# A change to a kernel

A Trainium2 kernel in raw Bass. Each change is traced through the code before it is run; then its result is given, and at the end why.

## The inputs

From the reference program:

~~~python
D_MODEL = 1024
BATCH = 1
SEQ = 256
DEPTH = 2
N_MIXERS = 2
N_A = (DEPTH + 1) // 2
N_B = DEPTH // 2
D_RNN = D_MODEL
RG_BLOCKS = 4
RG_BLOCK = D_RNN // RG_BLOCKS
RG_CONV = 4
RG_C = 8.0
GLA_HEADS = 4
GLA_DK = D_MODEL // 2 // GLA_HEADS
GLA_DV = D_MODEL // GLA_HEADS
GLA_RANK = 16
GLA_TAU = 16.0
GLA_CHUNK = 64
GLA_QK = GLA_HEADS * GLA_DK
GLA_IN = 2 * GLA_QK + 2 * D_MODEL + GLA_RANK
D_FF = ((8 * D_MODEL // 3 + 127) // 128) * 128
FFN_CONV = 3
EPS = 1e-6
DEPTH_2 = 4
N_MIXERS_2 = 3
HEAD_DIM = 64
N_HEADS = D_MODEL // HEAD_DIM
MIX_WIDTH = N_HEADS * HEAD_DIM
ROT_DIM = HEAD_DIM // 4
ROPE_THETA = 500000.0
Q_BLOCK = 128
IDX_HEADS = 8
IDX_DIM = 64
IDX_ROT = IDX_DIM // 4
TOPK_MAX = 256
DSA_BLOCK = 32
FOX_HEADS = N_HEADS
MLA_HEADS = N_HEADS
MLA_NOPE = 64
MLA_ROPE = 32
MLA_V = 64
Q_LORA = 384
KV_LORA = 256
D_FF_2 = 2816
ALPHA = (2.0 * DEPTH_2) ** 0.25
BETA = (8.0 * DEPTH_2) ** -0.25
LN_EPS = 1e-5
RMS_EPS = 1e-6
N_DSA = (DEPTH_2 + 2) // 3
def setup_inputs(seed=0):
    out = dict(first_inputs(seed))
    for name, value in second_inputs(seed + 1).items():
        if name != "x":
            out[name + "_2"] = value
    return out
def setup_inputs(seed=0):
    import zlib
    import numpy as np
    out = dict(_drawn_inputs(seed))
    spreads = {}
    factors = {'ffn_conv_b': 5.353,
     'rg_conv_b': 3.688,
     'rg_ba': 8.0,
     'rg_bx': 8.0,
     'gla_b_alpha': 8.0,
     'mla_q_norm_g_2': 8.0,
     'mla_kv_norm_g_2': 8.0}
    for name, (base, spread) in spreads.items():
        noise = np.random.default_rng([zlib.crc32(name.encode()), seed]).standard_normal(out[name].shape)
        drawn = base * np.exp(spread * noise) if base else spread * noise
        out[name] = __import__('jax').numpy.asarray(drawn.astype(out[name].dtype))
    for name, factor in factors.items():
        out[name] = (out[name] * factor).astype(out[name].dtype)
    return out
~~~

## The kernel

This version passes the check below. Parts that the changes do not touch are left out, as marked.

~~~python
from contextlib import ExitStack
import numpy as np
import concourse.bass as bass
from concourse import mybir
F32 = mybir.dt.float32
F32R = mybir.dt.float32r
I32 = mybir.dt.int32
ALU = mybir.AluOpType
ACT = mybir.ActivationFunctionType
AXX = mybir.AxisListType.X
P = 128
D = 1024
# ... lines 13 to 22 left out
def offsets(items):
    at, out = 0, {}
# ... lines 25 to 69 left out
UNITS = stage_units()
FIRST = [sum(len(s) for s in UNITS[:n]) for n in range(len(UNITS) + 1)]
NU = FIRST[-1]
class Events:
    def __init__(self):
        self.count, self.at, self.final = {}, {}, False
    def up(self, sem, *names, by=1):
        n = self.count[sem.num] = self.count.get(sem.num, 0) + by
        for name in names:
            assert not self.final or self.at[name] == (sem, n), name
            self.at[name] = (sem, n)
        return sem, by
    def on(self, *name):
        return self.at[name] if self.final else self.at.get(name, (None, 0))
    def now(self, sem):
        return sem, self.count.get(sem.num, 0)
class Blank:
    def then_inc(self, sem, by):
        return self
# ... lines 89 to 93 left out
class Queue:
    def __init__(self, e):
        self.e, self.seen = e, {}
    def wait_ge(self, sem, value):
        if value and value > self.seen.get(sem.num, 0):
            self.seen[sem.num] = value
            self.e.wait_ge(sem, value)
def background():
    pieces, taken = {}, {}
# ... lines 103 to 106 left out
    after = [FIRST[1] + 6 + 3 * i + j for i in range(8) for j in (0, 0, 0, 0, 2, 2)]
    after += [FIRST[3] + 3 + 3 * i for i in range(8)]
    for n, h in enumerate(after, 24):
        pieces.setdefault(h, []).append(n)
        if n >= 72:
            loads.setdefault(FIRST[3] + 4 if n < 75 else after[n - 27] + 6, []).append(n)
        v, half = 2 + n // 8, n // 4 % 2
        if n % 4 == 3 and v not in (8, 9, 10):
            if n >= 72:
                sums.setdefault(h + 2, []).append((v, half))
            elif (h - FIRST[1]) % 3:
                sums.setdefault(h + 2, []).append((v, half))
                taken.setdefault(h + 3, []).append((v, half))
# ... lines 120 to 126 stand in the diff
    return pieces, sums, taken, loads, 24 + len(after)
def program(nc, W, A2, xin, pvd, cnd, normg, adab, lng, lnb, glag, out):
    ctx = ExitStack()
    with ctx:
        def sb(name, shape, dt=F32):
            return ctx.enter_context(nc.sbuf_tensor(name, shape, dt))
        def sem(name):
            return ctx.enter_context(nc.semaphore(name))
# ... lines 135 to 165 left out
        acc = ctx.enter_context(nc.psum_tensor("acc", [P, 4, 512], F32))
        cbs = ctx.enter_context(nc.psum_tensor("cb", [P, 2, 512], F32))
        cb = [cbs[:, i, :] for i in range(2)]
        mbs = ctx.enter_context(nc.psum_tensor("mb", [P, 2, 512], F32))
        mb = [mbs[:, i, :] for i in range(2)]
        s_mm, s_hi, s_lo = sem("s_mm"), sem("s_hi"), sem("s_lo")
        s_ac, s_dv, s_po = sem("s_ac"), sem("s_dv"), sem("s_po")
# ... lines 173 to 176 left out
        s_pv, s_c0, s_c1, s_cm, s_adr, s_x, s_gl, s_out = (
            sem(f"s_{n}") for n in ("pv", "c0", "c1", "cm", "adr", "x", "gl", "out"))
        ev = Events()
        up, on, now = ev.up, ev.on, ev.now
# ... lines 181 to 197 left out
        def c3(ap, a):
            return ap.rearrange("p (a b) -> p a b", a=a)
        def arena(*sizes):
            at, outs = 0, []
            for n in sizes:
                outs.append(AR[:, at:at + n])
                at += n
            return outs
        def acc_t(t):
            return acc[:, 2 * t:2 * t + 2, :].rearrange("p a b -> p (a b)")
# ... lines 208 to 211 left out
        pieces, sums, taken, loads, npieces = background()
# ... lines 213 to 228 left out
        def psum(bank):
            kind, i = bank
            return acc[:, i, :] if kind == "acc" else cb[i] if kind == "cb" else mb[i]
# ... lines 232 to 234 left out
        def view(key):
            return psum(where[key])
        rg_xc, rg_rr, rg_ig, rg_aa = (c3(v, 8) for v in arena(2048, 2048, 2048, 2048))
        rg_conv = [cb[j % 2] for j in range(4)]
# ... lines 239 to 247 stand in the diff
        LEVELS = (128, 64, 32, 16, 8, 4, 2, 1)
        def score_tiles(b):
            return [(0, 1)] if b == 128 else [(0, 0), (1, 1)]
        def halves(ap, b):
            return ap.rearrange("p (n two b) -> p n two b", two=2, b=b)
        d_q, d_k, d_ix, d_kd, d_qT, d_kT, d_wk, d_scr = arena(2048, 2048, 1168, 256, 2048, 2048, 512, 3072)
# ... lines 254 to 257 left out
        f_q, f_k, f_c, f_l, f_e, f_cq, f_scr, f_p = arena(2048, 2048, 256, 256, 256, 32, 2048, 6144)
# ... lines 259 to 271 left out
        f_PT, at = [], 0
        for t, _ in by_head:
# ... lines 274 to 298 left out
        def tail(name):
            S, W, T = (lambda *a: [("step", i) for i in a]), (lambda *a: [("weigh", i) for i in a]), lambda t, g: [("turn", t, g)]
# ... lines 301 to 303 left out
            if name == "mla":
                return (W(0, 1, 2, 3) + S(9) + W(4, 5, 6, 7) + T(0, 0) + T(0, 1),
                        S(10) + S(11) + S(12) + W(8, 9) + S(13) + S(14) + W(10, 11) + S(15) + W(12, 13) + T(1, 0) + S(17)
                        + W(14, 15) + T(1, 1))
            return (S(11) + W(4, 5, 6, 7) + T(0, 0) + T(0, 1),
                    S(12) + S(13) + W(8, 9) + S(14) + S(15) + W(10, 11) + S(17) + W(12, 13) + T(1, 0) + W(14, 15) + T(1, 1))
# ... lines 310 to 316 stand in the diff
                ring[kind] ^= kind == "cb" or block[0] >= FIRST[4]
                return kind, i
            def claim(at, key):
                if at in held:
                    q.wait_ge(*on("free", held[at]))
                held[at], where[key] = key, at
                return psum(at)
            def unit():
                h = block[0]
                block[0] += 1
                q.wait_ge(*on("hi", h))
                q.wait_ge(*on("lo", h))
                return h, whi[h % NH], wlo[h % NH]
# ... lines 330 to 332 left out
            def turn(b, t):
                src = turned_from(b)
                for half in range(2):
                    to = claim(("acc", 2 * t + half), ("turn", b, t, half))
                    q.wait_ge(*(on("normed", b, t, half) if b == 0 else on("normed", b, t)))
                    for j in range(4):
# ... lines 339 to 346 stand in the diff
            def hook(h):
                for v, half in sums.get(h, ()):
                    vector_sum(v, half)
            def chan(key, at, b, beside=None, every=0):
                h, wh, wl = unit()
                to = claim(at, key)
# ... lines 353 to 410 left out
            def rows_units(kss, lh, ll, ready, key, first=False, last=False, width=1024, between=None, beside=None,
# ... lines 412 to 417 left out
                for t in range(2):
                    tk = slice(t * 128, t * 128 + 128)
# ... lines 420 to 467 left out
            def ffn(n):
# ... lines 469 to 471 left out
                for t in range(2):
                    tk = slice(t * 128, t * 128 + 128)
# ... lines 474 to 533 left out
            def rglru(n):
# ... lines 535 to 553 left out
                for i in range(2):
                    held["acc", i], held["cb", i] = ("input", 0), ("input", 1)
                hook(h0)
                hook(h1)
                for j in range(4):
                    chan(("gel", j), ("acc", 3 - j % 2), n)
                def ready(t, k):
                    q.wait_ge(*on("yh", k // 2))
                    q.wait_ge(*on("yl", k // 2))
                out_units(n, lambda k: rg_xh[:, k, :], lambda k: rg_xl[:, k, :], ready)
            def gla(n):
                h, wh, wl = unit()
# ... lines 566 to 571 stand in the diff
                        turned_ready(n, t, k // 4)
                        for m, (a, y) in enumerate(((wh, hTh), (wh, hTl), (wl, hTh))):
                            ins = pe.matmul(to[:, tk], a[:, k * 128:k * 128 + 128], y[:, k, tk],
                                            start=k == 0 and m == 0, stop=k == 7 and m == 2)
                ins.then_inc(*up(s_mm, ("full", ("za",))))
                for hp in range(2):
                    to = claim(bank("cb"), ("zp", hp))
                    q.wait_ge(*on("zh"))
                    q.wait_ge(*on("zl"))
                    for j in range(2):
                        w = slice(1024 + (2 * hp + j) * 128, 1024 + (2 * hp + j) * 128 + 128)
                        for m, (a, y) in enumerate(((wh, g_zh), (wh, g_zl), (wl, g_zh))):
# ... lines 584 to 596 stand in the diff
                            ins = pe.matmul(to[:, hd * 128:hd * 128 + 128], a4[:, hd, tk * 128:tk * 128 + 128],
                                            b4[:, hd, tq * 128:tq * 128 + 128], start=True, stop=True)
                        ins.then_inc(*up(s_mm, ("full", ("sc", b, tk))))
# ... lines 600 to 607 stand in the diff
                        q.wait_ge(*on("attn"))
                        q.wait_ge(*on("gv", 1))
                        for j in range(2):
                            hd = 2 * hp + j
                            for kt in range(t + 1):
                                lhs = g_AT4[:, t, hd, :] if kt == t else g_AO3[:, hd, :]
# ... lines 614 to 619 stand in the diff
                    for j in range(4):
                        i = 4 * half + j
                        ins = pe.transpose(to[:, j * 128:j * 128 + 128], z[:, t, i * 128:i * 128 + 128], ident)
                    ins.then_inc(*up(s_mm, ("full", ("gy", t, half))))
                def beside_rows():
# ... lines 625 to 639 stand in the diff
            def scores_of(name, parts, kind, ready):
                to = [claim(bank(kind), (name, "s", i)) for i in parts]
                for i in parts:
                    ready(i)
# ... lines 644 to 665 left out
            def turn_share(name, i):
# ... lines 667 to 669 left out
                q.wait_ge(*on(name, "exp", i))
# ... lines 671 to 673 left out
            def weigh(name, i):
                t, h0 = order[name][i]
                g = h0 // 8
                at, key = ("acc", 2 * t + g), (name, "o", t, g)
# ... lines 678 to 694 left out
            def step(name, s, kind, ready):
                scores, turns = steps(name)[s]
# ... lines 697 to 919 left out
            for u in range(0, NADA, 2):
                q.wait_ge(*on("raw", u))
                for k in (u, u + 1):
                    for half in range(2):
                        c0 = (k % 2) * 1024 + half * 512
# ... lines 925 to 945 left out
        def scalar_program(q):
            ac = q.e
# ... lines 948 to 960 left out
            def copy(to, src, *names, scale=1.0):
                ac.activation(to, src, ACT.Copy, scale=scale).then_inc(*up(s_ac, *names))
# ... lines 963 to 968 left out
            def norm(b, t):
                _, _, scale = mods[b]
# ... lines 971 to 1017 left out
            def unit(h):
                highs(h + NH)
# ... lines 1020 to 1024 left out
            def ffn(n):
# ... lines 1026 to 1040 left out
                def taps(p, i, key, to):
                    w, bias = "fw%d" % (n // 2), "fb%d" % (n // 2)
                    c0 = (22 if i else 0) + 2 * p
# ... lines 1044 to 1076 left out
                        taps(1, 0, ("up", n, 1, 0), tmp(0, 1))
# ... lines 1078 to 1083 left out
                        taps(p, 0, ("up", n, p, 0), tmp(0, p % 2))
# ... lines 1085 to 1098 left out
                        taps(p, 1, ("up", n, p, 1), tmp(2, p % 2))
# ... lines 1100 to 1112 left out
            def rglru(n):
# ... lines 1114 to 1116 left out
                for j in range(4):
# ... lines 1118 to 1120 left out
                    for i in range(2):
                        c = 2 * j + i
                        ac.activation(rg_xc[:, c, :], p3[:, i, :], ACT.Identity, bias=pvc("rgb", c),
                                      scale=pvc("rgw", 24 + c)).then_inc(*up(s_ac, ("rgtap", j, i)))
# ... lines 1125 to 1129 left out
                for g in range(4):
                    for w2, bias in enumerate(("ba", "bx")):
                        key = ("gate", g, w2)
                        q.wait_ge(*on("full", key))
                        for jc in range(2):
                            c = 2 * g + jc
                            src = view(key)[:, jc * 256:jc * 256 + 256]
                            dst = src if w2 else rg_rr[:, c, :]
                            names = [("in", g) if w2 else ("free", key)] if jc else []
                            ac.activation(dst, src, ACT.Sigmoid, bias=pvc(bias, c)).then_inc(*up(s_ac, *names))
# ... lines 1140 to 1142 left out
                for hf in range(2):
                    for c in range(4 * hf, 4 * hf + 4):
                        ac.activation(rg_aa[:, c, :], rg_rr[:, c, :], ACT.Exp, scale=nsp[:, c:c + 1]).then_inc(*up(s_ac))
                    q.wait_ge(*on("gated", 2 + hf))
                    q.wait_ge(*on("xl", 3))
                    for c in range(4 * hf, 4 * hf + 4):
                        ac.activation(rg_in[hf][:, c % 4, :], rg_rr[:, c, :], ACT.Tanh, scale=sp4[:, c:c + 1]).then_inc(
# ... lines 1150 to 1154 left out
                for hf in range(2):
                    ac.activation(rg_in[hf], rg_in[hf], ACT.Sqrt).then_inc(*up(s_ac, ("rgroot", hf)))
# ... lines 1157 to 1160 left out
                for j in range(4):
# ... lines 1162 to 1169 left out
                    ac.activation(sj, c3(view(("gel", j)), 2) if j > 1 else sj, ACT.Gelu_apprx_tanh).then_inc(
# ... lines 1171 to 1180 left out
            def gla(n):
                h = FIRST[n]
                second(n)
                q.wait_ge(*on("full", ("za",)))
                copy(g_zh, view(("za",))[:, 0:256], ("zh",))
                q.wait_ge(*on("full", ("zp", 1)))
                unit(h)
                q.wait_ge(*on("zmin"))
# ... lines 1189 to 1211 stand in the diff
                            q.wait_ge(*on("full", (("gv",), t)))
                            copy(g_v3[:, t, :], acc_t(t), ("gv", t), ("free", (("gv",), t)))
                    unit(h + 5 + i)
                    if i < 7:
# ... lines 1216 to 1226 stand in the diff
                        key = ("go", t, hp)
                        q.wait_ge(*on("full", key))
                        for j in range(2):
                            hd = 2 * hp + j
                            ac.activation(z[:, t, hd * 256:hd * 256 + 256], view(key)[:, j * 256:j * 256 + 256], ACT.Square,
                                          accum_out=ss[:, hd:hd + 1]).then_inc(*up(s_ac, *([("gsq", t)] if hd == 3 else [])))
                    q.wait_ge(*now(s_ac))
                    ac.activation(rs, ss, ACT.Sqrt, bias=ep6, scale=1.0 / 256).then_inc(*up(s_ac, ("groot", t)))
# ... lines 1235 to 1239 left out
            def exps(name, i):
# ... lines 1241 to 1245 left out
                for j in range(2):
                    at = 16 * t + h0 + 2 * j
                    ac.activation(s3[:, j, :], s3[:, j, :], ACT.Exp, bias=nm[:, j:j + 1], accum_out=rs[:, at:at + 1]).then_inc(
# ... lines 1249 to 1269 left out
            def dsa(n, name):
# ... lines 1271 to 1280 left out
                def index(*heads):
                    for hd in heads:
                        q.wait_ge(*on("full", (name, "i", hd)))
                        to = view((name, "i", hd))[:, 0:384]
                        ac.activation(to, to, ACT.Relu, scale=0.125).then_inc(*up(s_ac, (name, "relu", hd)))
# ... lines 1286 to 1327 left out
            def fox(n, name):
# ... lines 1329 to 1335 left out
                ac.activation(f_l, fb, ACT.Identity, bias=pvc("fox")).then_inc(*up(s_ac))
                ac.activation(fb, fb, ACT.Identity, bias=pvc("fox")).then_inc(*up(s_ac, ("flogit",)))
                q.wait_ge(*on("fmin"))
                ac.activation(f_e, f_e, ACT.Exp).then_inc(*up(s_ac))
# ... lines 1340 to 1344 left out
                def qk_out(j, m):
                    key = ("fqk", m, j)
                    q.wait_ge(*on("full", key))
                    copy(c3((f_q, f_k)[m], 8)[:, 2 * j:2 * j + 2, :], c3(view(key), 2), ("fqk", m, j), ("free", key),
                         scale=1.0 if m else 0.125)
# ... lines 1350 to 1372 left out
            def mla(n, name):
                h = FIRST[n]
                second(n)
                def squares(t):
# ... lines 1377 to 1382 left out
                    ac.activation(small(f"mr{t}", 2), ssq, ACT.Sqrt, bias=ep6).then_inc(*up(s_ac, ("mroot", t)))
# ... lines 1384 to 1428 left out
            ac.activation(c8, pvc("c", 0, 8), ACT.Silu).then_inc(*up(s_ac, ("cact",)))
            e1 = small("lp1", 8)
            q.wait_ge(*on("lam"))
            ac.activation(e1, e1, ACT.Exp).then_inc(*up(s_ac, ("elam",)))
# ... lines 1433 to 1446 left out
        def vector_program(q):
            dv = q.e
            def chain():
                q.wait_ge(*now(s_dv))
            def vector_half(v, half):
                key = ("vec", v, half)
                sl = slice(half * 512, half * 512 + 512)
                dst, src, role = mod_row(v)[:, sl], view(key), v % 3
                q.wait_ge(*on("full", key))
                names = [("free", key)] + ([("mod", v)] if half else [])
                if role == 0:
                    dv.tensor_copy(dst, src).then_inc(*up(s_dv, *names))
                    return
                q.wait_ge(*on("row", row_of[v]))
                if role == 1:
                    dv.scalar_tensor_tensor(out=dst, in0=src, scalar=1.0, in1=dst, op0=ALU.add, op1=ALU.mult).then_inc(
                        *up(s_dv, *names))
                else:
                    dv.tensor_tensor(dst, src, dst, ALU.mult).then_inc(*up(s_dv, *names))
            def piece(n):
# ... lines 1467 to 1469 left out
                for k in (k0, k0 + 1):
                    src, names = rows_of(n)[:, k % 2, :], [("pieceused", n)] if k % 2 else []
                    chain()
                    if k == 0:
# ... lines 1474 to 1477 left out
                        dv.scalar_tensor_tensor(out=to[0:24, :], in0=adr, scalar=ident[0:24, i:i + 1], in1=to[0:24, :],
                                                op0=ALU.mult, op1=ALU.add).then_inc(*up(s_dv))
                    elif k < 7:
                        dv.scalar_tensor_tensor(out=to, in0=src, scalar=c8[:, k:k + 1], in1=to, op0=ALU.mult,
                                                op1=ALU.add).then_inc(*up(s_dv, *names))
# ... lines 1483 to 1490 stand in the diff
                for v, half in taken.get(h, ()):
                    vector_half(v, half)
                for n in pieces.get(h, ()):
                    piece(n)
            def unit(h):
                hook(h)
            def gated(b, t):
                gate = mods[b][0]
                yt = acc_t(t)
# ... lines 1500 to 1503 left out
            def norm(b, t):
                gate, shift, scale = mods[b]
# ... lines 1506 to 1508 left out
                if gate is not None:
# ... lines 1510 to 1514 left out
                    dv.scalar_tensor_tensor(out=xt, in0=yt, scalar=s, in1=xt, op0=ALU.mult, op1=ALU.add).then_inc(
# ... lines 1516 to 1518 left out
                if scale is not None:
                    q.wait_ge(*on("x", b, t))
                    q.wait_ge(*on("mod", scale))
                    q.wait_ge(*on("mod", shift))
                    dv.tensor_tensor(zt, xt, mod_row(scale), ALU.mult).then_inc(*up(s_dv, *freed(scale)))
# ... lines 1524 to 1526 left out
                    dv.scalar_tensor_tensor(out=zt, in0=zt, scalar=s, in1=mod_row(shift), op0=ALU.mult,
                                            op1=ALU.add).then_inc(*up(s_dv, ("normed", b, t)))
            def first_norm(t):
# ... lines 1530 to 1533 left out
                for half in range(2):
# ... lines 1535 to 1542 left out
                    dv.tensor_tensor(z[:, t, sl], z[:, t, sl], mod_row(0)[:, sl], ALU.add).then_inc(
                        *up(s_dv, ("normed", 0, t, half), *([("normed", 0, t)] if half else [])))
            def layer_norm(b, t):
# ... lines 1546 to 1558 left out
                dv.scalar_tensor_tensor(out=yt, in0=zt, scalar=nm, in1=gb[r % 2][:, :], op0=ALU.add, op1=ALU.mult).then_inc(
# ... lines 1560 to 1564 left out
                dv.scalar_tensor_tensor(out=xt, in0=yt, scalar=s, in1=gb[(r + 1) % 2][:, :], op0=ALU.mult,
                                        op1=ALU.add).then_inc(
                    *up(s_dv, ("x", b, t), ("normed", b, t),
                        *([("rowfree", r + 1)] if t else []), *([("free", (("sum", b - 1), t))] if stays else [])))
            def low_of(dst, src, high, *names):
                dv.tensor_tensor(dst, src, high.bitcast(F32), ALU.subtract).then_inc(*up(s_dv, *names))
# ... lines 1571 to 1602 left out
            def ffn(n):
# ... lines 1604 to 1614 left out
                def taps(p, i, key, to):
                    w = "fw%d" % (n // 2)
                    c0 = (22 if i else 0) + 2 * p
# ... lines 1618 to 1663 left out
                        taps(p, 0, ("up", n, p, 0), tmp(0, p % 2))
# ... lines 1665 to 1670 left out
                        taps(p, 1, ("up", n, p, 1), tmp(2, p % 2))
# ... lines 1672 to 1681 left out
            def softplus():
# ... lines 1683 to 1687 left out
                dv.tensor_scalar(s1, e1, 2.0, None, ALU.add).then_inc(*up(s_dv))
# ... lines 1689 to 1696 left out
                for n in (15, 13, 11, 9, 7, 5, 3):
                    chain()
                    dv.scalar_tensor_tensor(out=e1, in0=e1, scalar=1.0 / n, in1=s2, op0=ALU.add, op1=ALU.mult).then_inc(*up(s_dv))
                chain()
                dv.scalar_tensor_tensor(out=e1, in0=e1, scalar=1.0, in1=s1, op0=ALU.add, op1=ALU.mult).then_inc(*up(s_dv))
# ... lines 1702 to 1704 left out
                dv.scalar_tensor_tensor(out=e1, in0=e1, scalar=2.0, in1=s2, op0=ALU.mult, op1=ALU.add).then_inc(*up(s_dv))
# ... lines 1706 to 1708 left out
            def rglru(n):
# ... lines 1710 to 1715 left out
                for j in range(4):
# ... lines 1717 to 1719 left out
                    for sh in (1, 2, 3):
# ... lines 1721 to 1723 left out
                        for i in range(2):
# ... lines 1725 to 1730 left out
                            dv.scalar_tensor_tensor(out=(o3 if sh == 3 else rg_xc[:, 2 * j:2 * j + 2, :])[:, i, sh:256], in0=src,
                                                    scalar=w, in1=rg_xc[:, c, sh:256], op0=ALU.mult, op1=ALU.add).then_inc(
# ... lines 1733 to 1752 left out
                for hf in range(2):
# ... lines 1754 to 1760 left out
                    for c in range(4):
                        dv.tensor_tensor_scan(rg_in[hf][:, c, :], rg_aa[:, 4 * hf + c, :], rg_in[hf][:, c, :], 0.0,
                                              ALU.mult, ALU.add).then_inc(*up(s_dv))
# ... lines 1764 to 1769 left out
                    for j in (2 * hf, 2 * hf + 1):
                        sj, si = slice(2 * j, 2 * j + 2), slice(j % 2 * 2, j % 2 * 2 + 2)
# ... lines 1772 to 1775 left out
                        vector_half(3, 1)
                some(4)
                vector_half(4, 0)
                some(2)
# ... lines 1780 to 1786 stand in the diff
                for hp in range(2):
                    key = ("zp", hp)
                    q.wait_ge(*on("full", key))
                    for j in range(2):
                        hd = 2 * hp + j
                        dv.tensor_scalar(g_PP[:, hd * 256:hd * 256 + 256], view(key)[:, j * 256:j * 256 + 256], pvc("bal", hd),
                                         None, ALU.add).then_inc(*up(s_dv, *([("free", key)] if j else [])))
                chain()
# ... lines 1795 to 1800 stand in the diff
                def decays(b):
                    count = 512 // b
                    if 1 < b < 64:
                        q.wait_ge(*on("exp", 2 * b))
                        q.wait_ge(*on("decayed", 2 * b))
                        S4 = halves(g_PP, b)
                        mid = S4[:, :, 0:1, b - 1:b].broadcast_to([P, count, 2, b])
# ... lines 1808 to 1829 stand in the diff
                        q.wait_ge(*on("gqk", j))
                    if b < 128:
                        for tk, _ in score_tiles(2 * b):
                            q.wait_ge(*on("full", ("sc", 2 * b, tk)))
                    dv.tensor_tensor(halves(g_QK, b)[:, :, 1, :], halves(g_q, b)[:, :, 1, :], halves(g_EE, b)[:, :, 1, :],
                                     ALU.mult).then_inc(*up(s_dv))
                    dv.tensor_tensor(halves(g_QK, b)[:, :, 0, :], halves(g_k, b)[:, :, 0, :], halves(g_EE, b)[:, :, 0, :],
                                     ALU.mult).then_inc(*up(s_dv, ("decayed", b)))
                def keep_scores(b):
                    for tk, tq in score_tiles(b):
                        key = ("sc", b, tk)
                        q.wait_ge(*on("full", key))
                        if b == 128:
                            dv.tensor_copy(g_AO, view(key)).then_inc(*up(s_dv, ("free", key)))
                        else:
                            li = {64: 0, 32: 1, 16: 2, 8: 3, 4: 4, 2: 5, 1: 6, 0: 7}[b]
                            mask = c3(cst("lvl"), 8)[:, li:li + 1, :].broadcast_to([P, 4, 128]).bitcast(I32)
                            q.wait_ge(*on("c1"))
                            chain()
                            dv.copy_predicated(g_AT4[:, tk, :, :], mask, c3(view(key), 4)).then_inc(
# ... lines 1850 to 1868 stand in the diff
                    q.wait_ge(*on("groot", t))
                    dv.reciprocal(rs, rs).then_inc(*up(s_dv))
                    chain()
                    for hd in range(4):
                        key, j = ("go", t, hd // 2), hd % 2
                        hs = slice(hd * 256, hd * 256 + 256)
                        dv.scalar_tensor_tensor(out=z[:, t, hs], in0=view(key)[:, j * 256:j * 256 + 256], scalar=rs[:, hd:hd + 1],
                                                in1=g_rt[t][:, hs], op0=ALU.mult, op1=ALU.mult).then_inc(
# ... lines 1877 to 1884 left out
            def biased(name, i):
# ... lines 1886 to 1893 left out
                if name == "fox":
                    for j in range(2):
                        hd = h0 + 2 * j
                        dv.scalar_tensor_tensor(out=s3[:, j, :], in0=p3[:, j, :], scalar=f_cq3[:, t, hd:hd + 1],
                                                in1=masks[name][:, t, 0:nk], op0=ALU.add, op1=ALU.add).then_inc(
                            *up(s_dv, *([("free", key)] if j else [])))
                else:
                    dv.scalar_tensor_tensor(out=s3, in0=p3, scalar=(96.0 if name == "mla" else 64.0) ** -0.5,
                                            in1=masks[name][:, t:t + 1, 0:nk].broadcast_to([P, 2, nk]), op0=ALU.mult,
                                            op1=ALU.add).then_inc(*up(s_dv, ("free", key)))
# ... lines 1904 to 1915 left out
            def step(name, s):
                scores, turns = steps(name)[s]
# ... lines 1918 to 1947 left out
            def copy_out(key, name, t, i0, cnt, dst):
                q.wait_ge(*on("full", (key, t, i0)))
                src = view((key, t, i0))[0:dst.shape[0], 0:cnt * 128]
                dv.tensor_copy(dst[:, i0:i0 + cnt, t * 128:t * 128 + 128], c3(src, cnt)).then_inc(
                    *up(s_dv, (*name, t, i0), ("free", (key, t, i0))))
            def rope(x4, t, half, cos, sin, T, outs, *names):
# ... lines 1954 to 1961 left out
                dv.tensor_tensor(outs[0], x4[:, :, 0, :], T4[:, :, 1, :], ALU.subtract).then_inc(*up(s_dv))
                dv.tensor_tensor(outs[1], x4[:, :, 1, :], T4[:, :, 0, :], ALU.add).then_inc(*up(s_dv, *names))
            def dsa(n, name):
# ... lines 1965 to 1973 left out
                for t in range(2):
                    q.wait_ge(*on("full", ((name, "ix"), t)))
                    dv.tensor_scalar(wsc[:, 8 * t:8 * t + 8], acc_t(t)[:, 576:584], 8.0 ** -0.5, None, ALU.mult).then_inc(*up(s_dv))
# ... lines 1977 to 2033 left out
                dv.tensor_copy(f_cq3, c3(view(key)[:, 0:256], 2)[:, :, 0:16]).then_inc(*up(s_dv, ("free", key)))
# ... lines 2035 to 2038 left out
            def mla(n, name):
                turned(n, 1)
                T = [m_T[:, 512 * t:512 * t + 512] for t in range(2)]
# ... lines 2042 to 2073 left out
                    dv.tensor_copy(m_qrT3[:, :, t * 128:t * 128 + 128], c3(view(key), 4)).then_inc(*up(s_dv, key, ("free", key)))
# ... lines 2075 to 2077 left out
                    dv.tensor_copy(c3(m_kT, 8)[:, 2 * g:2 * g + 2, :], c3(view(key), 2)).then_inc(*up(s_dv, key, ("free", key)))
# ... lines 2079 to 2085 left out
                dv.tensor_copy(m_krT, view(key)[:, 0:256]).then_inc(*up(s_dv, key, ("free", key)))
# ... lines 2087 to 2207 left out
        ev.final, ev.count = True, {}
# ... lines 2209 to 2211 left out
        def _(e):
            tensor_program(Queue(e))
        @block.scalar
        def _(e):
            scalar_program(Queue(e))
        @block.vector
        def _(e):
            vector_program(Queue(e))
        @block.gpsimd
        def _(e):
            pool_program(Queue(e))
        @block.sync
        def _(e):
# ... lines 2225 to 2242 left out
def lay_out(a):
    U = [("ada", v, q) for q in range(4) for v in range(2)] + [s for n in UNITS for s in n]
    W = np.zeros((len(U), P, 2048), np.float32)
# ... lines 2246 to 2249 left out
    for u, s in enumerate(U):
        k = s[0]
        w = W[u]
        if k == "ada":
            _, v, q = s
            m = a["ada_w"][v // 6, q * 256:q * 256 + 256, (v % 6) * D:(v % 6) * D + D]
            w.reshape(P, 2, D)[:] = m.reshape(2, P, D).transpose(1, 0, 2)
        elif k == "chan":
            _, name, i, c0 = s
            w.reshape(P, 8, 256)[:] = a[name][i, :, c0:c0 + 256].reshape(8, P, 256).transpose(1, 0, 2)
        elif k == "both":
            _, name, i, half = s
            m = a[name][i, 512 * half:512 * half + 512].reshape(4, P, 2 * FF).transpose(1, 0, 2)
            w.reshape(P, 4, 512)[:] = np.concatenate([m[:, :, 0:256], m[:, :, FF:FF + 256]], axis=2)
        elif k == "tok":
            _, name, i, j = s
            w.reshape(P, 2, D)[:] = a[name][i, j * 256:j * 256 + 256, :].reshape(2, P, D).transpose(1, 0, 2)
        elif k == "cols":
            _, name, i, j, c0 = s
            w.reshape(P, 2, D)[:] = a[name][i, j * 256:j * 256 + 256, c0:c0 + D].reshape(2, P, D).transpose(1, 0, 2)
        elif k == "three":
            _, name, i, j, c0, n = s
# ... lines 2272 to 2332 left out
~~~

## The check

Each version is built for the chip and then run in the instruction-level simulator with its race detector on. The run must end, and the outputs must be finite and agree with the reference within bounds. A version can fail by a data race, a semaphore race, a deadlock, NaN or inf, wrong values, a read of memory that it has not written, or a refusal by the build. The simulator fills memory that was never written with NaN and refuses most reads of bytes that still belong to an earlier tile.

## Change 1, to the kernel above

~~~diff
--- before.py
+++ after.py
@@ -120,7 +120,8 @@
             else:
                 sums.setdefault(h + 2, []).append((v, half))
                 taken.setdefault(h + 3, []).append((v, half))
-    taken[FIRST[3] - 4] = [(v, half) for v in (8, 9, 10) for half in range(2)]
+    taken[FIRST[2]] = [(v, half) for v in (8, 9) for half in range(2)]
+    taken[FIRST[3] - 4] = [(10, half) for half in range(2)]
     for h in sums:
         if not FIRST[1] <= h < FIRST[2]:
             taken[h] = sums[h]
@@ -239,9 +240,10 @@
         rg_in = [b[:, 0:2, :].rearrange("p a (b c) -> p (a b) c", b=2) for b in (acc, cbs)]
         rg_gg = c3(z[:, :, :].rearrange("p a b -> p (a b)"), 8)
         rg_xh, rg_xl = c3(ARR[:, 0:2048], 8), c3(ARR[:, 2048:4096], 8)
-        g_q, g_k, g_v, _, g_gg, g_QK, g_MS, g_AT, g_AO, g_n = arena(1024, 1024, 2048, 3072, 1024, 1024, 256, 1024, 512, 256)
+        g_q, g_k, g_v, _, g_gg, g_QK, _, g_AT, g_AO, g_n = arena(1024, 1024, 2048, 3072, 1024, 1024, 256, 1024, 512, 256)
         g_rt = [g_gg, g_QK]
         g_PP, g_EE = z[:, 1, :], z[:, 0, :]
+        g_P128, g_MS = acc_t(0), acc[:, 3, 0:256]
         g_q4, g_k4, g_v3, g_AO3 = c3(g_q, 4), c3(g_k, 4), c3(g_v, 2), c3(g_AO, 4)
         g_AT4 = g_AT.rearrange("p (t h b) -> p t h b", t=2, h=4)
         g_zh, g_zl = ARR[:, 0:256], ARR[:, 256:512]
@@ -310,7 +312,7 @@
         def tensor_program(q):
             pe = q.e
             ring = {"cb": 0, "mb": 0}
-            held = {("mb", 1): ("pieces",)}
+            held = {("mb", 1): ("pieces", 0)}
             block = [0]
             def bank(kind):
                 i = ring[kind]
@@ -339,8 +341,8 @@
                         i = 4 * half + j
                         ins = pe.transpose(to[:, j * 128:j * 128 + 128], src[:, t, i * 128:i * 128 + 128], ident)
                     ins.then_inc(*up(s_mm, ("full", ("turn", b, t, half))))
-            def vector_sum(v, half):
-                to = claim(bank("cb" if v < 2 or (v, half) in ((8, 1), (9, 0), (10, 0), (10, 1)) else "mb"), ("vec", v, half))
+            def vector_sum(v, half, at=None):
+                to = claim(at or bank("cb" if v < 2 else "mb"), ("vec", v, half))
                 q.wait_ge(*on("added", v, half))
                 ins = pe.matmul(to, ones[:, 0:128], added_in(v, half), start=True, stop=True)
                 ins.then_inc(*up(s_mm, ("full", ("vec", v, half))))
@@ -566,6 +568,10 @@
                 to = claim(bank("cb"), ("za",))
                 for t in range(2):
                     if t:
+                        for half in range(2):
+                            vector_sum(8, half, ("acc", half))
+                        for half in range(2):
+                            vector_sum(9, half, ("mb", half))
                         turn(n, 1)
                     tk = slice(t * 128, t * 128 + 128)
                     for k in range(8):
@@ -584,13 +590,16 @@
                             ins = pe.matmul(to[:, j * 256:j * 256 + 256], a[:, w], y, start=m == 0, stop=m == 2)
                     ins.then_inc(*up(s_mm, ("full", ("zp", hp)), *([("unit", h)] if hp else [])))
                 hook(h)
+                for i in (0, 1):
+                    held["acc", i] = ("sums128",)
+                held["acc", 3] = ("scanmask",)
                 for j in range(4):
                     chan(("gqk", j), bank("cb"), n)
                 lh, ll = (lambda k: hTh[:, k, :]), (lambda k: hTl[:, k, :])
-                def scores(b):
+                def scores(i, b):
                     a4, b4 = (c3(g_QK, 4), c3(g_QK, 4)) if b else (g_k4, g_q4)
                     for tk, tq in score_tiles(b):
-                        to = claim(bank("mb" if tk == tq == 0 else "cb"), ("sc", b, tk))
+                        to = claim(("mb", i % 2) if tk == tq == 0 else bank("cb"), ("sc", b, tk))
                         if b:
                             q.wait_ge(*on("decayed", b))
                         for hd in range(4):
@@ -600,8 +609,8 @@
                 for i, b in enumerate(LEVELS):
                     j = i % 4
                     rows_unit((2 * j, 2 * j + 1), lh, ll, lambda t, k: None, ("gv" if i < 4 else "gr",), j == 0, j == 3)
-                    scores(b)
-                scores(0)
+                    scores(i, b)
+                scores(8, 0)
                 for t in range(2):
                     for hp in range(2):
                         to = claim(("acc", 2 + hp) if t else bank("cb"), ("go", t, hp))
@@ -614,6 +623,7 @@
                                 ins = pe.matmul(to[:, j * 256:j * 256 + 256], lhs, g_v3[:, kt, hd * 256:hd * 256 + 256],
                                                 start=kt == 0, stop=kt == t)
                         ins.then_inc(*up(s_mm, ("full", ("go", t, hp))))
+                vector_sum(10, 0, ("mb", 0))
                 def turn_result(t, half):
                     to = claim(("acc", 2 + half) if t else bank("cb"), ("gy", t, half))
                     q.wait_ge(*on("gz", t))
@@ -625,15 +635,13 @@
                     for half in range(2):
                         turn_result(1, half)
                         yield
-                    for v in (8, 9, 10):
-                        for half in range(2):
-                            vector_sum(v, half)
-                            yield
                 def ready(t, k):
                     q.wait_ge(*on("gyh", t, k // 4))
                     q.wait_ge(*on("gyl", t, k // 4))
                 turn_result(0, 0)
                 turn_result(0, 1)
+                vector_sum(10, 1, ("mb", 1))
+                held["mb", 1] = ("pieces", 1)
                 beside = beside_rows()
                 rows_units([(2 * j, 2 * j + 1) for j in range(4)], lh, ll, ready, ("sum", n), first=True, last=True,
                            beside=beside, after=12, every=4, at_half=beside, early=[(8, lambda: turn(n + 1, 0))])
@@ -1189,23 +1197,25 @@
                 ac.activation(g_EE, g_EE, ACT.Exp).then_inc(*up(s_ac))
                 q.wait_ge(*now(s_ac))
                 ac.activation(g_EE, g_EE, ACT.Ln, bias=ones[:, 0:1]).then_inc(*up(s_ac, ("zln",)))
+                def decays(b):
+                    S = {128: g_P128, 64: g_PP, 1: g_gg}.get(b, g_EE)
+                    q.wait_ge(*on("scan" if b < 128 else "span", b))
+                    if b < 128:
+                        q.wait_ge(*on("decayed", 2 * b))
+                    ac.activation(halves(g_EE, b)[:, :, 1, :], halves(S, b)[:, :, 1, :], ACT.Exp, scale=1.0 / 16).then_inc(
+                        *up(s_ac))
+                    q.wait_ge(*on("span", b))
+                    ac.activation(halves(g_EE, b)[:, :, 0, :], halves(g_EE, b)[:, :, 0, :], ACT.Exp,
+                                  scale=(-1.0 if 1 < b < 64 or b == 128 else 1.0) / 16).then_inc(
+                        *up(s_ac, ("exp", b), *([("free", ("sums128",))] if b == 128 else [])))
                 for j in range(4):
                     key = ("gqk", j)
                     q.wait_ge(*on("full", key))
                     unit(h + 1 + j)
                     dst = (g_q4 if j < 2 else g_k4)[:, 2 * (j % 2):2 * (j % 2) + 2, :]
                     copy(dst, c3(view(key), 2), ("gqk", j), ("free", key), scale=128.0 ** -0.5 if j < 2 else 1.0)
-                def decays(b):
-                    S = g_EE if 1 < b < 64 else g_PP if b > 1 else g_gg
-                    q.wait_ge(*on("scan", b))
-                    if b < 128:
-                        q.wait_ge(*on("decayed", 2 * b))
-                    ac.activation(halves(g_EE, b)[:, :, 1, :], halves(S, b)[:, :, 1, :], ACT.Exp, scale=1.0 / 16).then_inc(
-                        *up(s_ac))
-                    q.wait_ge(*on("span", b))
-                    ac.activation(halves(g_EE, b)[:, :, 0, :], halves(g_EE, b)[:, :, 0, :], ACT.Exp,
-                                  scale=(-1.0 if 1 < b < 64 else 1.0) / 16).then_inc(*up(s_ac, ("exp", b)))
-                decays(128)
+                    if j == 1:
+                        decays(128)
                 for i, b in enumerate(LEVELS):
                     if i == 3:
                         for t in range(2):
@@ -1216,11 +1226,7 @@
                         decays(LEVELS[i + 1])
                 for t in range(2):
                     q.wait_ge(*on("full", (("gr",), t)))
-                    q.wait_ge(*on("decayed", 1))
-                    q.wait_ge(*on("exp", 1))
-                    if t:
-                        q.wait_ge(*on("full", ("sc", 1, 1)))
-                    ac.activation(g_rt[t], acc_t(t), ACT.Silu).then_inc(*up(s_ac, ("gsilu", t), ("free", (("gr",), t))))
+                    ac.activation(acc_t(t), acc_t(t), ACT.Silu).then_inc(*up(s_ac, ("gsilu", t)))
                 for t in range(2):
                     ss, rs = small(f"gss{t}", 4), small(f"grs{t}", 4)
                     for hp in range(2):
@@ -1483,8 +1489,8 @@
                     else:
                         if v > 2 and v not in (8, 9, 10):
                             q.wait_ge(*on("full", ("vec", v - 1 if v < 8 else 7, half)))
-                        if n == npieces - 1:
-                            names = names + [("free", ("pieces",))]
+                        if n in (71, npieces - 1):
+                            names = names + [("free", ("pieces", int(n > 71)))]
                         dv.scalar_tensor_tensor(out=added_in(v, half), in0=src, scalar=c8[:, k:k + 1], in1=to, op0=ALU.mult,
                                                 op1=ALU.add).then_inc(*up(s_dv, ("added", v, half), *names))
             def hook(h):
@@ -1780,7 +1786,6 @@
             def gla(n):
                 h = FIRST[n]
                 turned(n, 1)
-                dv.memset(g_MS, 1.0).then_inc(*up(s_dv))
                 dv.memset(g_AT, 0.0).then_inc(*up(s_dv))
                 q.wait_ge(*on("zh"))
                 low_of(g_zl, view(("za",))[:, 0:256], g_zh, ("zl",), ("free", ("za",)))
@@ -1795,6 +1800,7 @@
                 dv.scalar_tensor_tensor(out=g_EE, in0=g_PP, scalar=-1.0, in1=g_PP, op0=ALU.mult, op1=ALU.min).then_inc(
                     *up(s_dv, ("zmin",)))
                 unit(h)
+                dv.memset(g_MS, 1.0).then_inc(*up(s_dv))
                 q.wait_ge(*on("zln"))
                 dv.scalar_tensor_tensor(out=g_gg, in0=g_PP, scalar=0.0, in1=g_EE, op0=ALU.min, op1=ALU.subtract).then_inc(
                     *up(s_dv))
@@ -1808,22 +1814,29 @@
                         chain()
                         dv.tensor_tensor(halves(g_EE, b), S4, mid, ALU.subtract).then_inc(*up(s_dv, ("scan", b), ("span", b)))
                         return
-                    if b > 1:
-                        chain()
-                        dv.memset(g_MS.rearrange("p (n b) -> p n b", b=b)[:, :, 0:1], 0.0).then_inc(*up(s_dv))
-                        if b < 128:
-                            q.wait_ge(*on("exp", 2 * b))
-                        chain()
+                    S = g_PP if b > 1 else g_gg
+                    if b < 128:
+                        q.wait_ge(*on("exp", 2 * b))
+                    if b == 1:
+                        ev.at["scan", b] = ev.at["scan", 64]
+                    chain()
+                    if b == 128:
                         for hd in range(4):
-                            hs = slice(hd * 256, hd * 256 + 256)
-                            dv.tensor_tensor_scan(g_PP[:, hs], g_MS, g_gg[:, hs], 0.0, ALU.mult, ALU.add).then_inc(
-                                *up(s_dv, *([("scan", b)] if hd == 3 else [])))
-                    else:
-                        ev.at["scan", b] = ev.at["scan", 64]
-                    S = g_PP if b > 1 else g_gg
-                    chain()
+                            c0, mid = hd * 256, g_P128[:, hd * 256 + 127:hd * 256 + 128]
+                            dv.tensor_scalar(g_EE[:, c0:c0 + 128], g_P128[:, c0:c0 + 128], mid, None, ALU.subtract).then_inc(
+                                *up(s_dv, *([("span", b)] if hd == 3 else [])))
+                        return
                     dv.tensor_tensor(halves(g_EE, b)[:, :, 0, :], halves(S, b)[:, :, 0, b - 1:b].broadcast_to([P, count, b]),
                                      halves(S, b)[:, :, 0, :], ALU.subtract).then_inc(*up(s_dv, ("span", b)))
+                def scans(b):
+                    to = g_P128 if b == 128 else g_PP
+                    chain()
+                    dv.memset(g_MS.rearrange("p (n b) -> p n b", b=b)[:, :, 0:1], 0.0).then_inc(*up(s_dv))
+                    chain()
+                    for hd in range(4):
+                        hs = slice(hd * 256, hd * 256 + 256)
+                        names = ([("scan", b)] + ([("free", ("scanmask",))] if b == 64 else [])) if hd == 3 else []
+                        dv.tensor_tensor_scan(to[:, hs], g_MS, g_gg[:, hs], 0.0, ALU.mult, ALU.add).then_inc(*up(s_dv, *names))
                 def decayed(b):
                     q.wait_ge(*on("exp", b))
                     for j in range(4):
@@ -1850,19 +1863,26 @@
                                 *up(s_dv, ("free", key), *([("attn",)] if b == 0 and tk else [])))
                 for j in range(4):
                     unit(h + 1 + j)
+                def gates(t):
+                    q.wait_ge(*on("gsilu", t))
+                    q.wait_ge(*on("gn"))
+                    dv.tensor_tensor(c3(g_rt[t], 4), c3(acc_t(t), 4), g_n.unsqueeze(1).broadcast_to([P, 4, 256]),
+                                     ALU.mult).then_inc(*up(s_dv, ("free", (("gr",), t))))
+                scans(128)
                 decays(128)
+                scans(64)
+                decayed(128)
                 for i, b in enumerate(LEVELS):
-                    decayed(b)
                     unit(h + 5 + i)
                     if i < 7:
                         decays(LEVELS[i + 1])
+                        decayed(LEVELS[i + 1])
+                    else:
+                        chain()
+                        gates(0)
                     keep_scores(b)
                 keep_scores(0)
-                for t in range(2):
-                    q.wait_ge(*on("gsilu", t))
-                    q.wait_ge(*on("gn"))
-                    dv.tensor_tensor(c3(g_rt[t], 4), c3(g_rt[t], 4), g_n.unsqueeze(1).broadcast_to([P, 4, 256]),
-                                     ALU.mult).then_inc(*up(s_dv))
+                gates(1)
                 chain()
                 for t in range(2):
                     rs = small(f"grs{t}", 4)
~~~

### Trace

1. The hunks, in order.
- `background`: `taken` for v=8,9 moves to `FIRST[2]`; v=10 stays at `FIRST[3]-4`.
- Arena: the `g_MS` slot is dropped; `g_P128` = acc banks 0-1, `g_MS` = acc bank 3, columns 0:256.
- `held["mb",1]` becomes `("pieces",0)`; `vector_sum` takes an explicit bank.
- PE `gla`, t=1: sums of v=8 into acc0/acc1, v=9 into mb0/mb1, before `turn(n,1)`.
- PE holds acc0/1 under `sums128`, acc3 under `scanmask`; tile (0,0) scores use mb `i%2`.
- PE sums v=10 into mb0 after `go`, mb1 after `turn_result(0,1)`; then `("pieces",1)`.
- ACT: `decays(128)` moves to j==1 and reads `g_P128`; Silu in place in PSUM, three waits removed.
- DVE: `pieces` freed at n=71 and last; memset of `g_MS` moved; new `scans`, `gates`, loop order.

2. New PSUM operands. `tensor_tensor_scan(to[:, hs], g_MS, g_gg[:, hs], ...)` has one PSUM tensor input (`g_MS`), with `g_gg` in SBUF. `tensor_scalar(g_EE, g_P128[...], mid, ...)` has a PSUM tensor and a PSUM pointer scalar. The Trainium skill, "PSUM — Partial Sum Buffer", limits VectorE to one tensor input from PSUM and does not count pointer scalars. `gates` reads `acc_t(t)` and SBUF `g_n`. All writes are fp32. Each operand is within those rules.

3. Are acc0/acc1 free when `scans(128)` writes them? PE's claims of acc0/1 for `("vec",8,half)` wait on the earlier turn's free. DVE `unit(h)` with h=`FIRST[2]` (gla is taken as stage 2, from the `taken` key) runs `vector_half` for (8,0),(8,1),(9,0),(9,1), each after `full ("vec",...)`. `scans` comes later on DVE and opens with `chain()`, which covers those reads. PE overwrites `held` for acc0/1 without waiting, but the next claim, by the first `rows_unit`, waits `free sums128`.

4. `sums128`. It is raised by the second Exp of ACT `decays(128)`. The first Exp reads `g_P128` halves 1 after `span 128`, raised by the fourth `tensor_scalar`, DVE's last access of acc0/1. ACT and DVE therefore never share those banks, and PE's write follows ACT's later instruction. The half-0 value is S−mid with scale −1/16, equal to the former (mid−S)/16.

5. acc3 as `g_MS`. PE's `turn(n,1)` fills acc2/3; DVE `turned(n,1)` runs first in `gla`. The ACT side of that turn is left out. PE's `za` matmuls at t=1 pass `turned_ready(n,1,..)`, and DVE has waited `zh`, which follows `full za`, so the turn's readers precede the memset. The memset of ones is followed by `chain()` in `scans`. `scans(128)` zeroes columns 0,128; `scans(64)` zeroes 0,64,128,192, after a `chain()` that covers the four scans. PE retakes acc3 on `free scanmask`. acc2 keeps its turn key.

6. `g_PP` and `g_EE`. `scans(64)` overwrites `g_PP`; its last reader, the `g_gg` computation, is chained. `decays(128)` on DVE writes `g_EE` halves 0 after `zln`. ACT's first Exp writes halves 1 after `span 128`, past the DVE read of `g_EE`. For b=64 ACT waits `scan 64`, `decayed 128`, then `span 64`. DVE `decays(64)` waits `exp 128`, and its `chain()` covers `decayed(128)`'s read of `g_EE`.

7. Deadlock in the front part? ACT at j==1 waits `span 128`. DVE before that runs `unit(h+1..h+4)`; for those h, `pieces` keys lie in stage 1 or from `FIRST[3]+3`, and `taken` there comes only from `sums`. The latest stage-1 key is `FIRST[1]+6+21+2`. Nothing there waits on `gqk` 2 or 3. PE `chan gqk 2` waits free of `gqk 0`, given at j=0. `decayed(128)` waits `gqk` 0..3, which ACT copies after `decays(128)`. No cycle forms.

8. `("pieces",0)`. mb1 is claimed at the start of gla and waits on piece 71, whose key `after[47]` = `FIRST[1]+29` lies before gla. `added` for v=8 (n 48-55) and v=9 (n 56-63) likewise come from stage 1. `("pieces",1)` replaces `("vec",10,1)` in `held`; DVE reads (10,1) at `FIRST[3]-4`, before pieces 72+ on the same queue, each of which opens with `chain()` after a wait on `full ("vec",10,1)` has passed.

9. Early `vector_half` for v=8,9. Role 2 (v=8) waits `row`, and role 0 (v=9) writes `mod_row(9)` directly. Whether those row buffers are free at `FIRST[2]` rests on `mod_row`, `row_of` and `freed`, which are left out.

10. Score loop, by hand. i=0: PE `scores(0,128)` uses tile (0,1), so cb; DVE does `decays(64)`, `decayed(64)` waiting `full ("sc",128,0)`, then `keep_scores(128)`. i=1: PE `scores(1,64)` claims mb1 (free vec(9,1)) and one cb. i=2: mb0 (vec(9,0)) and the other cb, whose last key sc128 was freed at DVE trip 0. i=3: mb1 needs free sc(64,0), given in DVE trip 1 after `decayed(32)`, which needs `exp 32` and `full sc 64`. The ring has depth two, so PE never waits on a keep that follows its own pending scores. i=7: mb1; `scores(8,0)`: mb0, freed at trip 6. `g_QK` is rewritten only after `full ("sc",2b)`.

11. `gv` copy at i=3 on ACT precedes `decays(8)`; PE's `gr` unit at i=4 waits that free. ACT needs `full gv`, which follows `scores(2,32)` only. Closed by `decayed 32` needing `exp 32` from ACT trip 1.

12. Removed Silu waits. Silu now touches only `acc_t(t)` after `full gr t`; those waits guarded `g_rt`, now written by DVE.
- `gates(0)` writes `g_gg`. Last ACT read: first Exp of `decays(1)`; `decayed(1)` at trip 6 waited `exp 1`. DVE's own read is covered by `chain()`.
- `gates(1)` writes `g_QK`. PE's last read is `sc 1`; `keep_scores(1)` waited `full ("sc",1,tk)` for both tiles, and `decayed(1)`'s write was chained at trip 7.
- `go` t=1 claims acc2/3 on `free gr 1` from `gates(1)`, which follows `keep_scores(0)` and needs only `gsilu 1`. ACT issues both Silus before waiting on `go`.

13. Tail. `vector_sum(10,0)` claims mb0 on free sc(0,0); (10,1) claims mb1 on free sc(1,0). Both are given. DVE reads them at `FIRST[3]-4`, inside the gla output units; PE issues both sums before `rows_units`, so `full` arrives. The shorter `beside_rows` yields twice; how `rows_units` treats an exhausted generator is left out. The mb ring index stays put, since `block[0] < FIRST[4]`.

14. Weighing. No printed access lacks an ordering wait, and no wait cycle appears in the hand-run loops. The riskiest new access is PE retaking acc0/1 after the `g_P128` scan, closed by `("free", ("sums128",))` on ACT's second Exp, which follows `span 128`. Next is the memset on acc3, closed through `zh`. The residual doubt lies in step 9's unseen row buffers, which would show as a race or deadlock. The forecast is a pass.

Verdict before the run: it passes the check (chance of passing: 66 in 100).

### Result

The version passed the check. It also gave the right result on a Trainium2 chip.

## Why change 1 passed

A near version failed with a data race:

~~~text
PsumBankConflict: PSUM bank conflict (core 0): Activation READ(acc) and the earlier DVE READ(acc) both use PSUM bank 0, partitions 0-31, and nothing orders them: the earlier instruction is DVE instruction #440 and engine Activation is only synchronized with DVE instructions through #438.
[cut]
~~~

From that version to this one:

~~~diff
--- before.py
+++ after.py
@@ -1200,5 +1200,5 @@
                 def decays(b):
                     S = {128: g_P128, 64: g_PP, 1: g_gg}.get(b, g_EE)
-                    q.wait_ge(*on("scan", b))
+                    q.wait_ge(*on("scan" if b < 128 else "span", b))
                     if b < 128:
                         q.wait_ge(*on("decayed", 2 * b))
~~~

The most exposed place was `g_P128 = acc_t(0)`, acc banks 0-1, now read by both DVE and ACT. After `scans(128)`, DVE's `decays(128)` issues four `dv.tensor_scalar(g_EE[:, c0:c0 + 128], g_P128[:, c0:c0 + 128], mid, ...)` and raises `("span", b)` on the fourth. ACT's first Exp reads `halves(S, b)[:, :, 1, :]` of the same banks.

The near version waited `on("scan", b)`, raised by the fourth scan, so that Exp could overlap those reads. The message names an Activation read and a DVE read of `acc`, bank 0. Activation was synchronized through #438, likely the last scan; #440 is the hd=0 or the hd=1 `tensor_scalar`, the two whose columns, 0:128 and 256:384, lie in bank 0. The columns are disjoint (ACT reads 128:256 and 384:512 there), but the Trainium skill, "PSUM — Partial Sum Buffer", states that a ScalarE read and a VectorE read in one bank and quadrant collide even on disjoint columns. Message and page agree. Before the change `S` was `g_PP` in SBUF, where these two reads needed no order.

The line `q.wait_ge(*on("scan" if b < 128 else "span", b))` holds ACT until all four reads complete, and `("free", ("sums128",))` on the second Exp then admits PE. The near version on a chip: not run.

The trace in hindsight. Step 4 decided it: the first Exp waits on `span 128`, DVE's last access of acc0/1. It did not state the read-against-read bank rule, and step 14 ranked PE's retake of those banks as riskier than this pair.

Two clauses of the trace are false, without effect on the forecast. Step 1 says the `g_MS` slot of the arena is dropped: only the name is, since the 256-column slot stays as `_`. Step 7 says ACT copies `gqk` 0..3 after `decays(128)`: it copies 0 and 1 before it, because the call stands under `if j == 1:`, and only 2 and 3 after it, so there is still no cycle.

Steps 5, 9 and 13 rested on left-out lines (the ACT side of the turn, `mod_row`/`row_of`/`freed`, `rows_units` with an exhausted `beside`); step 3 guessed that gla is stage 2, and step 7 leaned on the partly printed `background`. The race-checked pass and the correct chip result settle those doubts for these inputs.

To carry over. When a change moves a buffer from SBUF into PSUM, recheck every wait between ScalarE and VectorE accesses to it by bank and quadrant, reads against reads included. A wait on the writer alone is not enough if the other engine still reads that bank afterwards.
